# A change to a kernel

A Trainium2 kernel in raw Bass. Each change is traced through the code before it is run; then its result is given, and at the end why.

## The inputs

From the reference program:

~~~python
D_MODEL = 1024
BATCH = 1
SEQ = 256
DEPTH = 4
N_MIXERS = 3
HEAD_DIM = 64
N_HEADS = 12
MIX_WIDTH = N_HEADS * HEAD_DIM
N_MEM = 256
N_MEM_HEADS = 4
MEM_WIDTH = N_MEM_HEADS * HEAD_DIM
ROPE_DIM = HEAD_DIM // 4
ROPE_THETA = 500000.0
POS_OFFSET_RANGE = 8192
IDX_HEADS = 8
IDX_DIM = 64
TOPK_MAX = 256
QBLOCK_A = 64
DIL_PAIRS = ((128, 1), (512, 4), (2048, 16))
B_GROUP_HEADS = 4
B_V_DIM = MIX_WIDTH // B_GROUP_HEADS
MOBA_BLOCK = 256
MOBA_TOPK = 3
QBLOCK_C = 16
D_FF = -(-8 * D_MODEL // (3 * 256)) * 256
ALPHA = (2 * DEPTH) ** 0.25
BETA = (8 * DEPTH) ** -0.25
LN_EPS = 1e-5
WIDTH_A = 3 * MIX_WIDTH + IDX_HEADS * IDX_DIM + IDX_HEADS + IDX_DIM + MEM_WIDTH
WIDTH_BC = 3 * MIX_WIDTH + MEM_WIDTH
DEPTH_2 = 2
RW_HEADS = 8
RW_HEAD = 64
RW_DIM = RW_HEADS * RW_HEAD
RW_LORA_W = 64
RW_LORA_A = 64
RW_LORA_G = 128
RW_SPLITS = [RW_DIM, 2 * RW_DIM, 3 * RW_DIM, 3 * RW_DIM + RW_LORA_W,
             3 * RW_DIM + RW_LORA_W + RW_LORA_A]
SG_GROUPS = 4
SG_CHUNK = 128
def setup_inputs(seed=0):
    out = dict(first_inputs(seed))
    for name, value in second_inputs(seed + 1).items():
        if name != "x":
            out[name + "_2"] = value
    return out
def setup_inputs(seed=0):
    import zlib
    import numpy as np
    out = dict(_drawn_inputs(seed))
    spreads = {}
    factors = {'mem_ln_g': 8.0,
     'mem_ln_b': 5.239,
     'idx_kn_g': 6.04,
     'idx_kn_b': 8.0,
     'rw_w2_2': 8.0,
     'rw_a0_2': 2.786,
     'rw_k_k_2': 6.945,
     'rw_k_a_2': 4.851,
     'rw_gn_g_2': 8.0,
     'rw_gn_b_2': 8.0,
     'sg_ln_g_2': 8.0,
     'sg_ln_b_2': 8.0,
     'mla_q_norm_2': 8.0,
     'mla_kv_norm_2': 8.0,
     'moe_b_group_2': 8.0,
     'moe_b_expert_2': 8.0}
    for name, (base, spread) in spreads.items():
        noise = np.random.default_rng([zlib.crc32(name.encode()), seed]).standard_normal(out[name].shape)
        drawn = base * np.exp(spread * noise) if base else spread * noise
        out[name] = jnp.asarray(drawn.astype(out[name].dtype))
    for name, factor in factors.items():
        out[name] = (out[name] * factor).astype(out[name].dtype)
    return out
~~~

## The kernel

This version passes the check below. Parts that the changes do not touch are left out, as marked.

~~~python
import math
from contextlib import ExitStack, contextmanager
import numpy as np
import concourse.bass as bass
from concourse import mybir
ALU = mybir.AluOpType
ACT = mybir.ActivationFunctionType
AX = mybir.AxisListType
F32 = mybir.dt.float32
I32 = mybir.dt.int32
U32 = mybir.dt.uint32
P = 128
D = 1024
SEQ = 256
NT = SEQ // P
KD = D // P
MASKED = -1.0e30
# ... lines 18 to 45 left out
GROUPS, PER_GROUP = 4, 8
EXPERTS = GROUPS * PER_GROUP
MOE_FF = 512
TOGETHER = 4
ROUNDS = EXPERTS // TOGETHER
PIECES = 6 * TOGETHER
PLACES = P // TOGETHER
COLUMNS = EXPERTS
# ... lines 54 to 62 stand in the diff
FFN_HELD = 3
FIRST_LAYERS = DEPTH
SECOND_LAYERS = DEPTH_2
ROOTS = NT * (1 + 2 * FIRST_LAYERS + len(range(0, FIRST_LAYERS, 3)) + 3 * SECOND_LAYERS
              + 3 * len(range(0, SECOND_LAYERS, 2)) + len(range(1, SECOND_LAYERS, 2)))
# ... lines 68 to 85 left out
def router_const(name):
    lo = ROUTER_CONST + CONST_AT[name][0] - CONST_AT["numbers"][0]
    return slice(lo, lo + CONST_AT[name][1])
# ... lines 89 to 91 left out
        at, n = CONST_AT[name]
# ... lines 93 to 113 left out
    put("numbers", np.tile(np.arange(EXPERTS), (P, 1)))
    put("places", np.tile(np.arange(PLACES), (P, 1)))
# ... lines 116 to 124 left out
    def skip(self, k=1):
        self.n += k
    def next(self, k=1):
        self.n += k
        return self.value()
    def due(self):
        self.n += 1
        return self.turn is not None or self.n > 0
    def value(self):
        if self.turn is None:
            return self.n
        i, per = self.turn
        assert self.n > 0
        return i * per + self.n
@contextmanager
def rounds(eng, count, per):
    first = {t: t.n for t in per}
# ... lines 142 to 151 left out
def build(nc, A, out):
    ctx = ExitStack()
    with ctx:
        def sem(name):
            return ctx.enter_context(nc.semaphore(name))
        def psum(name, banks):
            return ctx.enter_context(nc.psum_tensor(name, [P, banks, 512], F32))
        ring = ctx.enter_context(nc.sbuf_tensor("ring", [P, RING, SLOT], F32))
# ... lines 160 to 163 left out
        ints = ctx.enter_context(nc.sbuf_tensor("ints", [P, 16 + SECOND_LAYERS], U32))
# ... lines 165 to 167 left out
        arena = ctx.enter_context(nc.sbuf_tensor("arena", [P, ARENA], F32))
        def at(offset, *dims):
            n = math.prod(dims)
            assert offset + n <= ARENA, (offset, dims)
            v = arena[:, offset:offset + n]
            if len(dims) == 1:
                return v
            names = "abcde"[:len(dims)]
            return v.rearrange(f"p ({' '.join(names)}) -> p {' '.join(names)}",
                               **dict(zip(names, dims)))
        xT = at(0, KD, SEQ)
        mixT = at(2048, KD, SEQ)
        memT = at(4096, KD, SEQ)
        PROJ = 6144
# ... lines 182 to 188 left out
        ATT = QKT + 21 * SEQ + NT * 512
        S1 = at(ATT, 2, NT, 1, SEQ)
        Pn = at(ATT + 3072, 2, NT, SEQ)
        PT = at(ATT + 4096, 2, NT, SEQ)
# ... lines 193 to 205 left out
        GATE = PROJ
        gates = at(GATE, NT, COLUMNS)
        logits36 = at(GATE + 80, NT, GROUPS + EXPERTS)
        picked = at(GATE + 160, NT, GROUPS, PER_GROUP)
        group_hot = at(GATE + 224, NT, GROUPS)
        group8 = at(GATE + 240, NT, 8)
        top8 = at(GATE + 256, NT, 8)
        router = at(GATE + 272, NT, 16)
        hot = at(GATE + 304, NT, EXPERTS)
        numbers = at(GATE + 368, EXPERTS)
        chosen = at(GATE + 400, NT, COLUMNS)
        place_of = at(GATE + 480, NT, COLUMNS)
        late_gates = at(GATE + 560, NT, EXPERTS)
        most = at(GATE + 624, 8)
        places = at(GATE + 640, PLACES)
        PAIR = GATE + 768
# ... lines 222 to 227 left out
        gathering = at(PAIR + 3840, NT, P)
        gated = at(PAIR + 4096, NT, P)
        moe_sum = at(2048, NT, D)
# ... lines 231 to 238 stand in the diff
        rw_G = at(RW + 2048, RW_HEADS, 4 * P)
# ... lines 240 to 269 left out
        latentT = at(2304, 4, SEQ)
# ... lines 271 to 276 stand in the diff
        bn = small[:, 32:56].rearrange("p (t f) -> p t f", t=NT)
# ... lines 278 to 289 left out
        lin = psum("lin", 4)
        trp = psum("trp", 2)
        sco = psum("sco", 2)
        slot_full = [sem(f"slot_full{s}") for s in range(RING + EXPERT_EXTRA)]
        slots_used = sem("slots_used")
        x_loaded, second_tile_loaded, input_loaded = sem("x_loaded"), sem("second_tile_loaded"), sem("input_loaded")
        proj_done = sem("proj_done")
# ... lines 297 to 312 left out
        selected, selection_used = sem("selected"), sem("selection_used")
        x_ordered = sem("x_ordered")
        pair_out, combined, y_added = sem("pair_out"), sem("combined"), sem("y_added")
        overflow_known = sem("overflow_known")
        rest_loaded = [sem(f"rest_loaded{n}") for n in range(SECOND_LAYERS)]
        rest_gate_up = [sem(f"rest_gate_up{n}") for n in range(SECOND_LAYERS)]
        rest_silu = [sem(f"rest_silu{n}") for n in range(SECOND_LAYERS)]
        rest_hidden = [sem(f"rest_hidden{n}") for n in range(SECOND_LAYERS)]
        rest_output = [sem(f"rest_output{n}") for n in range(SECOND_LAYERS)]
        rest_added = [sem(f"rest_added{n}") for n in range(SECOND_LAYERS)]
        gm_full, gm_done = sem("gm_full"), sem("gm_done")
        vec_for_pe, vec_for_act = sem("vec_for_pe"), sem("vec_for_act")
        act_for_pe, act_for_vec = sem("act_for_pe"), sem("act_for_vec")
        pe_for_act, pe_for_vec = sem("pe_for_act"), sem("pe_for_vec")
# ... lines 327 to 332 left out
        dve_step = sem("dve_step")
        root_asked, root_done = sem("root_asked"), sem("root_done")
        pool_step = sem("pool_step")
# ... lines 336 to 341 stand in the diff
            return [(t, k) for t in range(NT) for k in range(NT) if k <= t or not causal_pair]
        def logit_columns(t, causal_pair):
            lo = t * (P if causal_pair else SEQ)
            return slice(lo, lo + (P * (t + 1) if causal_pair else SEQ))
# ... lines 346 to 349 left out
        def cross_bank(h, b):
            return sco[:, b, 0:SEQ] if h == XA_HEADS - 1 else lin[:, 2 * ((h + 1) % 2) + b, 0:SEQ]
# ... lines 352 to 359 left out
        def _(sp):
            free = Tally(slots_used, ahead=RING)
            place = [0]
            def slot():
                if free.due():
                    sp.wait_ge(slots_used, free.value())
                s = place[0] % RING
                place[0] += 1
                return s
            def load(s, lo, hi, src):
                dst = ring[:, s, lo:hi]
                if len(src.shape) == 3:
                    dst = dst.rearrange("p (k n) -> p k n", k=src.shape[1])
                sp.dma_start(dst, src).then_inc(slot_full[s], 16)
            def load_chunk(w, c, n, per=4):
                K = w.shape[0]
                per = min(per, K // P)
                for k in range(0, K // P, per):
                    load(slot(), 0, per * n,
                         w[k * P:(k + per) * P, c:c + n].rearrange("(k p) n -> p k n", p=P))
# ... lines 380 to 382 left out
            def load_units_out(w):
                def halves(s, u, c):
                    for e in range(2):
                        src = w[384 * u + 192 * e:384 * u + 192 * e + 192, c:c + 512].rearrange("(j r) n -> r j n", r=64)
                        place_at = UNIT_ORDER.index(3 * u) % 4
                        dst = ring[64 * e:64 * e + 64, s, 512 * place_at:512 * (place_at + 3)].rearrange("p (j n) -> p j n", j=3)
# ... lines 389 to 413 left out
            def load_moe(layer):
                s = slot()
                v = ring[:, s, 0:KD * 36].rearrange("p (k n) -> p k n", k=KD)
                for lo, hi, name in ((0, GROUPS, "moe_w_group_2"), (GROUPS, 36, "moe_w_expert_2")):
                    sp.dma_start(v[:, :, lo:hi], A[name][layer].rearrange("(k p) n -> p k n", p=P)).then_inc(slot_full[s], 16)
                load(s, 512, 516, rows(A["moe_b_group_2"][layer]))
# ... lines 420 to 432 stand in the diff
                    for m, src in enumerate((src for part in same_parts for src in part), i * PIECES):
                        s = slots[m]
                        if m >= RING + EXPERT_EXTRA:
                            sp.wait_ge(slots_used, before + m - RING - EXPERT_EXTRA + 1)
                        elif s < RING:
                            sp.wait_ge(slots_used, before + (s - before) % RING - RING + 1)
# ... lines 439 to 444 left out
                with sp.If(overflow):
                    sp.wait_ge(slots_used, place[0])
                    with rounds(sp, EXPERTS, {t_added: 1}) as i:
                        sp.wait_ge(rest_added[layer], t_added.next())
                        for n, src in enumerate(pieces(i, "(k p) n -> p k n")):
                            dst = ring[:, n, :].rearrange("p (k n) -> p k n", k=src.shape[1])
                            sp.dma_start(dst, src).then_inc(rest_loaded[layer], 16)
# ... lines 452 to 489 left out
            for layer in range(SECOND_LAYERS):
# ... lines 491 to 522 left out
                else:
# ... lines 524 to 530 left out
                    for w in (A["mla_wq_b_2"][j], A["mla_wkv_b_2"][j]):
                        for k in range(2):
                            load(slot(), 0, w.shape[1], w[k * P:(k + 1) * P, :])
                    load_linear(A["mla_w_out_2"][j])
                load_ln(A["ln1_g_2"][layer], A["ln1_b_2"][layer])
                if layer == 0:
                    load(slot(), 0, SLOT, A["mem_2"][0].rearrange("(t p) d -> p t d", p=P))
# ... lines 538 to 545 stand in the diff
                load_moe(layer)
                if layer + 1 < SECOND_LAYERS:
                    load_chunk(A["xa_wkv_2"][layer + 1], 0, 512)
# ... lines 549 to 554 left out
        def _(pe):
            full = [Tally(s) for s in slot_full]
            place = [0]
            t_proj = Tally(proj_done, ahead=2)
# ... lines 559 to 571 left out
            t_vec, t_act = Tally(vec_for_pe), Tally(act_for_pe)
            tr_items = [0]
            lin_items = [0]
            pairs_done = [0]
            def slot(loads=1):
                s = place[0] % RING
                place[0] += 1
                pe.wait_ge(slot_full[s], full[s].next(16 * loads))
                return s
# ... lines 581 to 583 left out
            def mm(o, lhsT, rhs, start=True, stop=True):
                return nc.tensor.matmul(o, lhsT, rhs, start=start, stop=stop)
# ... lines 586 to 612 left out
            def even_lin():
                lin_items[0] += lin_items[0] % 2
# ... lines 615 to 643 left out
            def linear_chunk(srcT, K, n, after_each=None):
                kt = K // P
                per = min(4, kt)
                pair = 2 * (lin_items[0] % 2)
                lin_items[0] += 1
                if t_proj.due():
                    pe.wait_ge(proj_done, t_proj.value())
                for k0 in range(0, kt, per):
                    s = slot()
                    w = ring[:, s, 0:per * n].rearrange("p (k n) -> p k n", k=per)
                    for t in range(NT):
                        for k in range(per):
                            last = mm(lin[:, pair + t, 0:n], srcT[:, k0 + k, t * P:(t + 1) * P], w[:, k, :],
                                      start=k0 + k == 0, stop=k0 + k == kt - 1)
                        if t == NT - 1:
                            last.then_inc(slots_used, 1)
                        if after_each is not None:
                            after_each()
# ... lines 662 to 664 left out
            def next_memory_kv(between):
                even_lin()
                pair = 2 * (lin_items[0] % 2)
# ... lines 668 to 679 left out
            def transposes(pieces, free_slots=0):
# ... lines 681 to 684 left out
                for j, src in enumerate(pieces):
# ... lines 686 to 688 left out
                    elif free_slots:
                        ins.then_inc(slots_used, 1)
# ... lines 691 to 703 left out
            def cross_scores(h):
                if t_exp.due():
                    pe.wait_ge(exp_done, t_exp.value())
# ... lines 707 to 711 left out
            def cross_turn(h):
                pe.wait_ge(p_done, t_p.next())
                for t in range(NT):
                    for k in range(NT):
# ... lines 716 to 729 stand in the diff
                pairs_done[0] += count
                def logits(i):
                    j = base + i
                    parts, _, causal_pair = pairs[i]
# ... lines 734 to 756 left out
                def values(i):
                    j = base + i
                    _, v, causal_pair = pairs[i]
                    pe.wait_ge(pair_PT_done, 2 * j + 2)
                    if j >= 2:
                        pe.wait_ge(pair_stored, j - 1)
                    if i == 0 and banks_free is not None:
                        banks_free()
                    bank = lin[:, 2 + j % 2, :]
                    for at_column, weights in ((0, v), (SEQ, None)):
                        for k in range(NT):
                            c = turned_columns(k, causal_pair)
                            lo = at_column + SEQ - (c.stop - c.start)
                            for e in range(2):
                                last = mm(bank[64 * e:64 * e + 64, lo:at_column + SEQ], weights[e][k] if weights else ones[:, :],
                                          pair_PT[j % 2][:, e, c], start=k == 0, stop=k == NT - 1)
                    last.then_inc(pair_summed, 1)
# ... lines 774 to 1058 left out
            def mla():
# ... lines 1060 to 1065 left out
                def columns_of_heads(w, width, first, free_slots=0):
                    for c in range(2):
                        pair = pair_of_banks()
# ... lines 1069 to 1087 left out
                pair = pair_of_banks()
# ... lines 1089 to 1096 left out
                for c in range(2):
                    pair = pair_of_banks()
# ... lines 1099 to 1103 left out
                pe.wait_ge(vec_for_pe, t_vec.next())
# ... lines 1105 to 1114 left out
                first = attend_pairs(pairs)
                output_linear(mixT, stored={b: (pair_stored, first + 1 + b) for b in range(KD)})
            def memory_attention(layer):
                if layer == 0:
                    even_lin()
                    linear_columns(memT, 2, lambda: x_columns(1, 2))
                    linear(memT, D, D)
# ... lines 1122 to 1128 stand in the diff
                    for h in range(2):
                        cross_scores(h)
                linear_columns(xT, 2, None, first_scores)
                first = t_pv.n + 4
                for h in range(0, XA_HEADS, 2):
                    for n in range(2):
                        cross_turn(h + n)
                    if h == 0:
                        pe.wait_ge(proj_done, t_proj.n + 2)
# ... lines 1138 to 1160 stand in the diff
                mm(sco[:, 1, 64:64 + COLUMNS], every, chosen[:, 0, :], stop=False)
# ... lines 1162 to 1172 stand in the diff
                    parts = []
                    for _ in range(TOGETHER):
# ... lines 1175 to 1178 left out
                def gather():
                    pe.wait_ge(selected, t_selected.next())
                    for half in range(2):
                        for k in range(4):
                            for t in range(NT):
                                last = mm(trp[:, banks[half], k * P:(k + 1) * P], moe_x[:, t, half, k, :], gathering[:, t, :],
                                          start=t == 0, stop=t == NT - 1)
                        last.then_inc(tr_full, 1)
                def combine(t):
                    for n in range(2):
                        last = mm(lin[:, 2 * (1 - t) + n, :], spreadT[:, t, :], pair_y[:, n * 512:(n + 1) * 512])
                    last.then_inc(combined, 1)
                pe.wait_ge(x_ordered, layer + 1)
                gather()
                t_y.skip(NT)
                for i in range(ROUNDS):
                    pe.wait_ge(tr_done, t_columns.next(2))
                    for gate_or_up in range(2):
                        for half in range(2):
                            parts = expert_parts(4)
                            for k in range(4):
                                for r, wk in zip(expert_rows, parts):
                                    last = mm(sco[r, gate_or_up, :], rowsT[:, 4 * half + k, r], wk[:, k, :],
                                              start=half + k == 0, stop=half == 1 and k == 3)
                                    if k == 3:
                                        last.then_inc(slots_used, 1)
# ... lines 1205 to 1216 left out
                    pe.wait_ge(selected, t_selected.next())
                    for t in range(NT):
                        last = nc.tensor.transpose(trp[:, banks[1], t * P:(t + 1) * P], gated[:, t, :], ident[:, :])
                    last.then_inc(tr_full, 1)
# ... lines 1221 to 1226 stand in the diff
                        for f in range(2):
                            for n in range(2):
                                for r, wd in zip(expert_rows, parts):
                                    last = mm(lin[r, n, :], pair_hT[:, 2 * half + f, r], wd[:, f, n * 512:(n + 1) * 512],
                                              start=half + f == 0, stop=half + f == 2)
                                    if f + n == 2:
                                        last.then_inc(slots_used, 1)
# ... lines 1234 to 1244 left out
                pe.wait_ge(y_added, t_y.n)
# ... lines 1246 to 1404 left out
        def _(act):
# ... lines 1406 to 1415 left out
            def even_lin():
                lin_items[0] += lin_items[0] % 2
            def evacuate_linear(K, N, dst):
                evacuate_chunks(K, chunks_of(N), dst)
# ... lines 1420 to 1435 left out
            def tile_columns(dstT, t):
                for b in range(0, KD, 4):
                    evacuate_transposes(dstT[:, b:b + 4, t * P:(t + 1) * P])
            def columns(dstT):
                for t in range(NT):
                    tile_columns(dstT, t)
# ... lines 1442 to 1595 left out
            def evacuate_columns(dst, chunks, scale=1.0):
                for c in chunks:
                    act.wait_ge(slots_used, used.next(2))
                    pair = 2 * (lin_items[0] % 2)
# ... lines 1600 to 1603 left out
            def mla():
                def evacuate_full(dst, scale=1.0):
                    act.wait_ge(lin_full, t_lin.next())
                    pair = 2 * (lin_items[0] % 2)
# ... lines 1608 to 1612 left out
                    nc.scalar.activation(dst, src, ACT.Copy, scale=scale).then_inc(proj_done, 1)
# ... lines 1614 to 1628 left out
            def memory_attention(layer):
# ... lines 1630 to 1636 stand in the diff
                    cross_exponents(h)
                evacuate_columns(xa_qT, (1,), scale)
                for h in range(0, XA_HEADS, 2):
# ... lines 1640 to 1643 left out
                            cross_exponents(2 + n)
# ... lines 1645 to 1656 stand in the diff
                last.then_inc(act_for_vec, 1)
                banks = [tr_items[0] % 2, 1 - tr_items[0] % 2]
                def gathered():
                    for half in range(2):
                        act.wait_ge(tr_full, t_tr.next())
# ... lines 1662 to 1667 stand in the diff
                    used.skip(2 * TOGETHER)
                    act.wait_ge(tr_full, t_tr.next())
                    nc.scalar.activation(pair_hT.rearrange("p a b -> p (a b)"), trp[:, banks[0], :], ACT.Copy).then_inc(tr_done, 1)
                    act.wait_ge(tr_full, t_tr.next())
                    nc.scalar.activation(spreadT.rearrange("p a b -> p (a b)"), trp[:, banks[1], 0:NT * P], ACT.Copy).then_inc(tr_done, 1)
                    if i + 1 < ROUNDS:
                        gathered()
                    act.wait_ge(slots_used, used.next(2 * TOGETHER))
                    nc.scalar.activation(pair_y, lin[:, 0:2, :].rearrange("p a b -> p (a b)"), ACT.Copy).then_inc(pair_out, 1)
# ... lines 1677 to 1682 stand in the diff
                    with rounds(act, EXPERTS, {t_gate_up: 4}):
                        for f in range(4):
                            act.wait_ge(rest_gate_up[layer], t_gate_up.next())
                            nc.scalar.activation(rest_silu_g, sco[:, 0, 0:SEQ], ACT.Silu).then_inc(rest_silu[layer], 1)
            columns(xT)
            for layer in range(FIRST_LAYERS):
# ... lines 1689 to 1693 left out
                if layer == 0:
                    used.skip(1)
                    columns(memT)
                    act.wait_ge(vec_for_act, t_vec.next())
                    nc.scalar.activation(small[:, 0:32], small[:, 96:128], ACT.Sin).then_inc(act_for_vec, 1)
# ... lines 1699 to 1749 left out
            for layer in range(SECOND_LAYERS):
# ... lines 1751 to 1755 left out
                tile_columns(xT, 0)
                if layer == 0:
                    used.skip(1)
                    columns(memT)
# ... lines 1760 to 1766 stand in the diff
                    evacuate_columns(xa_kT, (0,))
                    used.skip(1)
                    columns(xT)
# ... lines 1770 to 1772 left out
        def _(pool):
# ... lines 1774 to 1782 left out
        def _(dve):
            used = Tally(slots_used)
            t_step = Tally(dve_step)
            t_proj = Tally(proj_done)
            t_act, t_pe = Tally(act_for_vec), Tally(pe_for_vec)
# ... lines 1788 to 1800 left out
            place = [0]
            def passed(n, loads=1):
                for _ in range(n):
                    ring_fill[place[0] % RING] += 16 * loads
                    place[0] += 1
                used.skip(n)
# ... lines 1807 to 2002 left out
            def spread(v, n):
                return v.unsqueeze(2).to_broadcast([P, v.shape[1], n])
# ... lines 2005 to 2022 left out
                def settle(ins):
                    ins.then_inc(dve_step, 1)
                    dve.wait_ge(dve_step, t_step.next())
# ... lines 2026 to 2227 left out
            def mla():
# ... lines 2229 to 2238 left out
                V.tensor_reduce(squares, mla_tmp, AX.X, ALU.add).then_inc(dve_step, 1)
# ... lines 2240 to 2248 left out
                dve.wait_ge(proj_done, t_proj.next())
# ... lines 2250 to 2255 left out
                dve.wait_ge(proj_done, t_proj.next())
# ... lines 2257 to 2260 left out
                        ins.then_inc(dve_step, 1)
                        dve.wait_ge(dve_step, t_step.next())
# ... lines 2263 to 2328 stand in the diff
                    ins = V.scalar_tensor_tensor(norm[:, t, :], e2[:, t, :], 1.0, total[:, t, :], ALU.add, ALU.mult)
                ins.then_inc(dve_step, 1)
                dve.wait_ge(dve_step, t_step.next())
                for t in tiles:
                    ins = V.reciprocal(first[:, t, :], norm[:, t, :])
                ins.then_inc(dve_step, 1)
                dve.wait_ge(dve_step, t_step.next())
                for t in tiles:
# ... lines 2337 to 2374 stand in the diff
                for i in range(ROUNDS):
                    dve.wait_ge(silu_done, t_silu.next())
                    dve.wait_ge(slots_used, used.next(4 * TOGETHER))
# ... lines 2378 to 2381 left out
                    if i == 0:
                        dve.wait_ge(overflow_known, layer + 1)
# ... lines 2384 to 2392 stand in the diff
                add_combined()
                dve.wait_ge(y_added, t_y.next(2))
                t_rest_silu, t_output, t_added = Tally(rest_silu[layer]), Tally(rest_output[layer]), Tally(rest_added[layer])
                with dve.If(overflow):
# ... lines 2397 to 2399 left out
                    with rounds(dve, EXPERTS, {t_rest_silu: 4, t_output: 1, t_added: 1}) as i:
                        for f in range(4):
                            dve.wait_ge(rest_silu[layer], t_rest_silu.next())
                            V.tensor_tensor(rest_hT[:, f, :], rest_silu_g, sco[:, 0, SEQ:2 * SEQ], ALU.mult).then_inc(rest_hidden[layer], 1)
# ... lines 2404 to 2408 left out
                        ins.then_inc(rest_added[layer], 1)
# ... lines 2410 to 2415 stand in the diff
                    for h in range(2):
# ... lines 2417 to 2438 left out
            V.tensor_copy(pos_f, ints[:, 0:NT].bitcast(I32)).then_inc(dve_step, 1)
# ... lines 2440 to 2527 left out
            for layer in range(SECOND_LAYERS):
# ... lines 2529 to 2532 left out
                passed(4)
                add_and_normalise(ALPHA_2)
# ... lines 2535 to 2542 stand in the diff
                moe(layer)
# ... lines 2544 to 2567 left out
~~~

## The check

Each version is built for the chip and then run in the instruction-level simulator with its race detector on. The run must end, and the outputs must be finite and agree with the reference within bounds. A version can fail by a data race, a semaphore race, a deadlock, NaN or inf, wrong values, a read of memory that it has not written, or a refusal by the build. The simulator fills memory that was never written with NaN and refuses most reads of bytes that still belong to an earlier tile.

## Change 1, to the kernel above

~~~diff
--- before.py
+++ after.py
@@ -54,9 +54,9 @@
 RING = 12
 SLOT = 2048
 EXPERT_EXTRA = 6
-def expert_slots(first):
-    early = [(first + s) % RING for s in range(RING - 2)]
-    late = [(first + s) % RING for s in range(RING - 2, RING)]
+def expert_slots(first, held):
+    early = [(first + s) % RING for s in range(RING - held)]
+    late = [(first + s) % RING for s in range(RING - held, RING)]
     cycle = early + [RING + s for s in range(EXPERT_EXTRA)] + late
     return [cycle[m % len(cycle)] for m in range(ROUNDS * PIECES)]
 FFN_UNITS = D_FF // (2 * P)
@@ -231,8 +231,8 @@
         moe_x = at(PAIR + 4352, NT, 2, 4, P)
         EXTRA = PAIR + 4352 + NT * D
         extra = at(EXTRA, EXPERT_EXTRA, SLOT)
-        rest_silu_g = at(EXTRA, SEQ)
-        rest_hT = at(EXTRA + 512, 4, SEQ)
+        rest_silu_g = at(EXTRA + 2 * SLOT, SEQ)
+        rest_hT = at(EXTRA + 2 * SLOT + 512, 4, SEQ)
         p_ab = at(PROJ, NT, AB_IN)
         RW = PROJ + NT * AB_IN
         rwT = at(RW, 4, 4, P)
@@ -271,6 +271,8 @@
         xa_v = at(PROJ, NT, D)
         xa_qT = at(PROJ + 2048, KD, SEQ)
         xa_kT = at(16128, KD, SEQ)
+        xa_late_v = at(PROJ + 2048 + 25 * SEQ, NT, 512)
+        kept_v = x[:, 0, :].rearrange("p (t n) -> p t n", t=NT)
         root_in, root_out, root_power = roots[:, 0:2, :], roots[:, 2:4, :], roots[:, 4, :]
         rope_cos = small[:, 0:16].rearrange("p (t f) -> p t f", t=NT)
         rope_sin = small[:, 16:32].rearrange("p (t f) -> p t f", t=NT)
@@ -336,6 +338,10 @@
         out_written = sem("out_written")
         def slot_rows(s):
             return ring[:, s, :] if s < RING else extra[:, s - RING, :]
+        def values_ahead(layer):
+            return layer + 1 < SECOND_LAYERS
+        def held_slots(layer):
+            return 4 if values_ahead(layer) else 2
         def kind_of(layer):
             return layer % 3
         def key_blocks(causal_pair):
@@ -420,13 +426,15 @@
                 load(s, 516, 548, rows(A["moe_b_expert_2"][layer]))
                 lo, hi = CONST_AT[ROUTER_PARTS[0]][0], sum(CONST_AT[ROUTER_PARTS[-1]])
                 load(s, ROUTER_CONST, ROUTER_CONST + hi - lo, A["consts"][:, lo:hi])
+                if values_ahead(layer):
+                    load_chunk(A["xa_wkv_2"][layer + 1], D + 512, 512)
                 def pieces(e, order):
                     for name in ("moe_w_gate_2", "moe_w_up_2"):
                         for k in range(2):
                             yield A[name][layer, e, k * 512:(k + 1) * 512, :].rearrange(order, p=P)
                     for f in range(2):
                         yield A["moe_w_down_2"][layer, e, f * 256:(f + 1) * 256, :].rearrange(order, p=P)
-                slots = expert_slots(place[0])
+                slots = expert_slots(place[0], held_slots(layer))
                 before = place[0]
                 for i in range(ROUNDS):
                     same_parts = zip(*[pieces(i * TOGETHER + n, "(p k) n -> p k n") for n in range(TOGETHER)])
@@ -538,8 +546,7 @@
                 if layer == 0:
                     load_linear(A["xa_wkv_2"][layer])
                 else:
-                    for c in (D, D + 512):
-                        load_chunk(A["xa_wkv_2"][layer], c, 512)
+                    load_chunk(A["xa_wkv_2"][layer], D, 512)
                 load_linear(A["xa_wq_2"][layer])
                 load_linear(A["xa_wo_2"][layer])
                 load_ln(A["ln2_g_2"][layer], A["ln2_b_2"][layer])
@@ -716,14 +723,17 @@
                         last = nc.tensor.transpose(trp[:, h % 2, k * SEQ + t * P:k * SEQ + (t + 1) * P],
                                                    Pn[:, h % 2, t, k * P:(k + 1) * P], ident[:, :])
                 last.then_inc(pt_full, 1)
-            def cross_values(h):
+            def cross_values(h, layer):
                 pe.wait_ge(pt_done, t_pt.next())
                 for b in range(2):
                     if t_pv.due():
                         pe.wait_ge(pv_done, t_pv.value())
                     for k in range(NT):
-                        last = mm(cross_bank(h, b), xa_v[:, k, 256 * h + P * b:256 * h + P * b + P], PT[:, h % 2, k, :],
-                                  start=k == 0, stop=k == NT - 1)
+                        if layer and h >= 2:
+                            v = xa_late_v[:, k, 256 * (h - 2) + P * b:256 * (h - 2) + P * b + P]
+                        else:
+                            v = xa_v[:, k, 256 * h + P * b:256 * h + P * b + P]
+                        last = mm(cross_bank(h, b), v, PT[:, h % 2, k, :], start=k == 0, stop=k == NT - 1)
                     last.then_inc(pv_full, 1)
             def attend_pairs(pairs, between=None, banks_free=None):
                 base, count = pairs_done[0], len(pairs)
@@ -1122,7 +1132,6 @@
                 else:
                     next_memory_kv(lambda: x_columns(1, 2))
                     pe.wait_ge(y_taken, t_taken.n)
-                    linear_chunk(memT, D, 512)
                 await_transposes()
                 def first_scores():
                     pe.wait_ge(proj_done, t_proj.n + 1)
@@ -1138,23 +1147,43 @@
                         for n in range(2):
                             cross_scores(2 + n)
                     for n in range(2):
-                        cross_values(h + n)
+                        cross_values(h + n, layer)
                 output_linear(mixT, stored={b: (pv_done, first + b + 1) for b in range(KD)})
+            def next_values():
+                even_lin()
+                pair = 2 * (lin_items[0] % 2)
+                lin_items[0] += 1
+                if t_proj.due():
+                    pe.wait_ge(proj_done, t_proj.value())
+                for half in range(2):
+                    w = ring[:, slot(), :].rearrange("p (k n) -> p k n", k=4)
+                    for t in range(NT):
+                        for k in range(4):
+                            ins = mm(lin[:, pair + t, :], memT[:, 4 * half + k, t * P:(t + 1) * P], w[:, k, :],
+                                     start=half + k == 0, stop=half == 1 and k == 3)
+                            if t == 1 and k == 3:
+                                ins.then_inc(slots_used, 1)
+                            yield
             def moe(layer):
                 await_transposes()
                 s = slot(5)
+                values_left = next_values() if values_ahead(layer) else iter(())
+                def values(n):
+                    for _ in range(n):
+                        next(values_left, None)
                 w = ring[:, s, 0:KD * 36].rearrange("p (k n) -> p k n", k=KD)
                 for t in range(NT):
                     if t == 1:
+                        values(4)
                         x_columns(1, 1)
                         await_transposes(1)
-                    o = sco[:, 0, t * 64:t * 64 + 36]
+                    o = sco[:, t, 0:36]
                     for k in range(KD):
                         if t == 1 and k == 4:
                             await_transposes()
                         mm(o, xT[:, k, t * P:(t + 1) * P], w[:, k, :], start=k == 0, stop=False)
-                    last = mm(o, ring[:, s, router_const("one")], ring[:, s, 512:548], start=False)
-                last.then_inc(pe_for_vec, 1)
+                    mm(o, ring[:, s, router_const("one")], ring[:, s, 512:548], start=False).then_inc(pe_for_vec, 1)
+                values(3)
                 pe.wait_ge(vec_for_pe, t_vec.next())
                 earlier, every = ring[:, s, router_const("earlier")], ring[:, s, router_const("all")]
                 mm(sco[:, 1, 0:COLUMNS], earlier, chosen[:, 0, :])
@@ -1162,11 +1191,12 @@
                 mm(sco[:, 1, 64:64 + COLUMNS], earlier, chosen[:, 1, :], start=False)
                 mm(sco[:, 1, 128:128 + COLUMNS], every, chosen[:, 0, :], stop=False)
                 mm(sco[:, 1, 128:128 + COLUMNS], every, chosen[:, 1, :], start=False).then_inc(slots_used, 1)
+                values(9)
                 banks = [tr_items[0] % 2, 1 - tr_items[0] % 2]
                 t_columns = Tally(tr_done)
                 t_columns.skip(tr_items[0])
                 expert_rows = [slice(n * PLACES, (n + 1) * PLACES) for n in range(TOGETHER)]
-                slots = expert_slots(place[0])
+                slots = expert_slots(place[0], held_slots(layer))
                 place[0] += ROUNDS * PIECES
                 next_slot = iter(slots)
                 def expert_parts(k):
@@ -1221,6 +1251,8 @@
                     if i:
                         pe.wait_ge(y_added, t_y.next())
                         t_y.skip(1)
+                    elif values_ahead(layer):
+                        pe.wait_ge(proj_done, t_proj.n + 2)
                     pe.wait_ge(tr_done, t_columns.next())
                     for half in range(2):
                         parts = expert_parts(2)
@@ -1630,7 +1662,7 @@
                 even_lin()
                 if layer == 0:
                     evacuate_columns(xa_kT, range(2))
-                evacuate_linear(D, D, xa_v)
+                evacuate_linear(D, D if layer == 0 else 512, xa_v)
                 scale = (D // XA_HEADS) ** -0.5
                 evacuate_columns(xa_qT, (0,), scale)
                 for h in range(2):
@@ -1645,12 +1677,13 @@
                     for n in range(2):
                         cross_outputs(h + n)
             def moe(layer):
-                used.skip(1)
-                for t in range(NT):
+                for t in range(NT):
+                    tile_columns(xT, t)
                     last = nc.scalar.activation(moe_x[:, t, :, :, :], x[:, t, :].rearrange("p (h f k) -> p h k f", h=2, k=4), ACT.Copy)
                 last.then_inc(x_ordered, 1)
-                act.wait_ge(vec_for_act, t_vec.next())
-                for t in range(NT):
+                used.skip(1)
+                for t in range(NT):
+                    act.wait_ge(vec_for_act, t_vec.next())
                     nc.scalar.activation(hot[:, t, 0:GROUPS], logits36[:, t, 0:GROUPS], ACT.Exp, bias=router[:, t, 8:9],
                                          accum_out=router[:, t, 9:10])
                     last = nc.scalar.activation(router[:, t, 11:12], router[:, t, 10:11], ACT.Exp)
@@ -1662,6 +1695,13 @@
                         nc.scalar.activation(rowsT[:, 4 * half:4 * half + 4, :].rearrange("p a b -> p (a b)"), trp[:, banks[half], :],
                                              ACT.Copy).then_inc(tr_done, 1)
                 gathered()
+                if values_ahead(layer):
+                    even_lin()
+                    act.wait_ge(slots_used, used.next(2))
+                    act.wait_ge(y_added, NT)
+                    lin_items[0] += 1
+                    proj_items[0] += 1
+                    nc.scalar.activation(kept_v, lin[:, 0:2, :], ACT.Copy).then_inc(proj_done, 1)
                 for i in range(ROUNDS):
                     act.wait_ge(slots_used, used.next(2 * TOGETHER))
                     nc.scalar.activation(pair_silu, sco[:, 0, :], ACT.Silu).then_inc(silu_done, 1)
@@ -1677,6 +1717,9 @@
                     if i == 0:
                         act.wait_ge(overflow_known, layer + 1)
                         overflow = act.value_load(ints[0:1, 16 + layer:17 + layer], min_val=0, max_val=1)
+                if values_ahead(layer):
+                    act.wait_ge(proj_done, proj_items[0])
+                    nc.scalar.activation(xa_late_v, kept_v, ACT.Copy).then_inc(act_for_vec, 1)
                 tr_items[0] += 4 * ROUNDS
                 t_gate_up = Tally(rest_gate_up[layer])
                 with act.If(overflow):
@@ -1760,7 +1803,6 @@
                 tile_columns(xT, 1)
                 memory_attention(layer)
                 used.skip(4 + 1)
-                columns(xT)
                 moe(layer)
                 if layer + 1 < SECOND_LAYERS:
                     even_lin()
@@ -2263,66 +2305,39 @@
                 ins.then_inc(vec_for_pe, 1)
                 t_proj.skip(2 + 2 + 2)
                 attend_pairs([causal] * (MLA_HEADS // 2), range(KD))
-            def route():
+            def route(layer):
                 s = own_slot(5)
+                places_known = used.n
+                if values_ahead(layer):
+                    passed(2)
+                    t_proj.skip(1)
                 V.memset(group8, MASKED)
+                V.memset(router, 0.0)
                 V.tensor_copy(numbers, ring[:, s, router_const("numbers")])
-                V.tensor_copy(places, ring[:, s, router_const("places")])
-                dve.wait_ge(pe_for_vec, t_pe.next())
-                V.tensor_copy(logits36, sco[:, 0, 0:128].rearrange("p (t n) -> p t n", t=NT)[:, :, 0:36])
-                V.memset(router, 0.0).then_inc(dve_step, 1)
-                dve.wait_ge(dve_step, t_step.next())
-                V.tensor_copy(group8[:, :, 0:GROUPS], logits36[:, :, 0:GROUPS]).then_inc(dve_step, 1)
-                dve.wait_ge(dve_step, t_step.next())
-                tiles = range(NT)
-                for t in tiles:
-                    ins = V.max(top8[:, t, :], group8[:, t, :])
-                ins.then_inc(dve_step, 1)
-                dve.wait_ge(dve_step, t_step.next())
-                for t in tiles:
+                def settle(ins):
+                    ins.then_inc(dve_step, 1)
+                    dve.wait_ge(dve_step, t_step.next())
+                settle(V.tensor_copy(places, ring[:, s, router_const("places")]))
+                for t in range(NT):
+                    dve.wait_ge(pe_for_vec, t_pe.next())
+                    V.tensor_copy(group8[:, t, 0:GROUPS], sco[:, t, 0:GROUPS])
+                    settle(V.tensor_copy(logits36[:, t, :], sco[:, t, 0:36]))
+                    settle(V.max(top8[:, t, :], group8[:, t, :]))
                     V.tensor_scalar(router[:, t, 8:9], top8[:, t, 0:1], -1.0, None, ALU.mult)
-                    ins = V.max_index(ints[:, 8 * t:8 * t + 8], top8[:, t, :], group8[:, t, :])
-                ins.then_inc(dve_step, 1)
-                dve.wait_ge(dve_step, t_step.next())
-                for t in tiles:
-                    ins = V.tensor_copy(router[:, t, 0:1], ints[:, 8 * t:8 * t + 1])
-                ins.then_inc(dve_step, 1)
-                dve.wait_ge(dve_step, t_step.next())
-                for t in tiles:
-                    ins = V.tensor_scalar(group_hot[:, t, :], numbers[:, 0:GROUPS], router[:, t, 0:1], 1.0, ALU.is_equal, ALU.subtract)
-                ins.then_inc(dve_step, 1)
-                dve.wait_ge(dve_step, t_step.next())
-                ins = V.tensor_scalar(group_hot, group_hot, -MASKED, None, ALU.mult)
-                ins.then_inc(dve_step, 1)
-                dve.wait_ge(dve_step, t_step.next())
-                for t in tiles:
-                    ins = V.tensor_tensor(picked[:, t, :, :], logits36[:, t, GROUPS:36].rearrange("p (g e) -> p g e", g=GROUPS),
-                                          spread(group_hot[:, t, :], PER_GROUP), ALU.add)
-                ins.then_inc(dve_step, 1)
-                dve.wait_ge(dve_step, t_step.next())
-                experts = [picked[:, t, :, :].rearrange("p g e -> p (g e)") for t in tiles]
-                for t in tiles:
-                    ins = V.max(top8[:, t, :], experts[t])
-                ins.then_inc(dve_step, 1)
-                dve.wait_ge(dve_step, t_step.next())
-                for t in tiles:
-                    ins = V.max_index(ints[:, 8 * t:8 * t + 8], top8[:, t, :], experts[t])
-                ins.then_inc(dve_step, 1)
-                dve.wait_ge(dve_step, t_step.next())
-                for t in tiles:
-                    ins = V.tensor_copy(router[:, t, 0:2], ints[:, 8 * t:8 * t + 2])
-                ins.then_inc(dve_step, 1)
-                for t in tiles:
-                    ins = V.tensor_tensor(router[:, t, 10:11], top8[:, t, 1:2], top8[:, t, 0:1], ALU.subtract)
-                ins.then_inc(vec_for_act, 1)
-                dve.wait_ge(dve_step, t_step.next())
-                for t in tiles:
-                    ins = V.tensor_scalar(chosen[:, t, 0:EXPERTS], numbers, router[:, t, 0:1], None, ALU.is_equal)
-                ins.then_inc(dve_step, 1)
-                dve.wait_ge(dve_step, t_step.next())
-                for t in tiles:
+                    settle(V.max_index(ints[:, 8 * t:8 * t + 8], top8[:, t, :], group8[:, t, :]))
+                    settle(V.tensor_copy(router[:, t, 0:1], ints[:, 8 * t:8 * t + 1]))
+                    settle(V.tensor_scalar(group_hot[:, t, :], numbers[:, 0:GROUPS], router[:, t, 0:1], 1.0, ALU.is_equal, ALU.subtract))
+                    settle(V.scalar_tensor_tensor(picked[:, t, :, :], spread(group_hot[:, t, :], PER_GROUP), -MASKED,
+                                                  logits36[:, t, GROUPS:36].rearrange("p (g e) -> p g e", g=GROUPS), ALU.mult, ALU.add))
+                    experts = picked[:, t, :, :].rearrange("p g e -> p (g e)")
+                    settle(V.max(top8[:, t, :], experts))
+                    V.tensor_tensor(router[:, t, 10:11], top8[:, t, 1:2], top8[:, t, 0:1], ALU.subtract).then_inc(vec_for_act, 1)
+                    settle(V.max_index(ints[:, 8 * t:8 * t + 8], top8[:, t, :], experts))
+                    settle(V.tensor_copy(router[:, t, 0:2], ints[:, 8 * t:8 * t + 2]))
+                    settle(V.tensor_scalar(chosen[:, t, 0:EXPERTS], numbers, router[:, t, 0:1], None, ALU.is_equal))
                     ins = V.scalar_tensor_tensor(chosen[:, t, 0:EXPERTS], numbers, router[:, t, 1:2], chosen[:, t, 0:EXPERTS], ALU.is_equal, ALU.add)
                 ins.then_inc(vec_for_pe, 1)
+                tiles = range(NT)
                 dve.wait_ge(act_for_vec, t_act.next())
                 e2, total, norm, first, second = [router[:, :, c:c + 1] for c in (11, 9, 12, 13, 14)]
                 for t in tiles:
@@ -2337,38 +2352,42 @@
                     ins = V.tensor_tensor(second[:, t, :], first[:, t, :], e2[:, t, :], ALU.mult)
                 ins.then_inc(dve_step, 1)
                 dve.wait_ge(dve_step, t_step.next())
-                for t in tiles:
+                dve.wait_ge(slots_used, places_known)
+                V.tensor_reduce(most[:, 0:1], sco[:, 1, 128:128 + EXPERTS], AX.X, ALU.max)
+                for t in range(NT):
+                    ins = V.tensor_copy(place_of[:, t, :], sco[:, 1, 64 * t:64 * t + COLUMNS])
+                settle(ins)
+            def gate_columns():
+                first, second = [router[:, :, c:c + 1] for c in (13, 14)]
+                for t in range(NT):
                     V.tensor_scalar(hot[:, t, :], numbers, router[:, t, 0:1], first[:, t, :], ALU.is_equal, ALU.mult)
                     ins = V.tensor_scalar(gates[:, t, 0:EXPERTS], numbers, router[:, t, 1:2], second[:, t, :], ALU.is_equal, ALU.mult)
                 ins.then_inc(dve_step, 1)
                 dve.wait_ge(dve_step, t_step.next())
-                for t in tiles:
-                    V.tensor_tensor(gates[:, t, 0:EXPERTS], gates[:, t, 0:EXPERTS], hot[:, t, :], ALU.add)
-                dve.wait_ge(slots_used, used.n)
-                V.tensor_reduce(most[:, 0:1], sco[:, 1, 128:128 + EXPERTS], AX.X, ALU.max)
-                for t in range(NT):
-                    ins = V.tensor_copy(place_of[:, t, :], sco[:, 1, 64 * t:64 * t + COLUMNS])
+                for t in range(NT):
+                    ins = V.tensor_tensor(gates[:, t, 0:EXPERTS], gates[:, t, 0:EXPERTS], hot[:, t, :], ALU.add)
                 ins.then_inc(dve_step, 1)
                 dve.wait_ge(dve_step, t_step.next())
             def check_overflow(layer):
                 V.tensor_scalar(ints[0:1, 16 + layer:17 + layer], most[0:1, 0:1], float(PLACES), None, ALU.is_gt).then_inc(overflow_known, 1)
             def moe(layer):
-                route()
-                def select(first):
-                    for dst, weight in ((gathering, chosen), (gated, gates)):
-                        for t in range(NT):
-                            for j in range(TOGETHER):
-                                column = slice(first + j, first + j + 1)
-                                ins = V.tensor_scalar(dst[:, t, PLACES * j:PLACES * j + PLACES], places, place_of[:, t, column],
-                                                      weight[:, t, column], ALU.is_equal, ALU.mult)
-                        ins.then_inc(selected, 1)
+                route(layer)
+                def select(first, dst, weight):
+                    for t in range(NT):
+                        for j in range(TOGETHER):
+                            column = slice(first + j, first + j + 1)
+                            ins = V.tensor_scalar(dst[:, t, PLACES * j:PLACES * j + PLACES], places, place_of[:, t, column],
+                                                  weight[:, t, column], ALU.is_equal, ALU.mult)
+                    ins.then_inc(selected, 1)
                 def add_combined():
                     for t in (1, 0):
                         dve.wait_ge(combined, t_combined.next())
                         dve.wait_ge(y_added, t_y.next())
                         V.tensor_tensor(moe_sum[:, t, :], moe_sum[:, t, :], lin[:, 2 * (1 - t):2 * (1 - t) + 2, :].rearrange("p a b -> p (a b)"),
                                         ALU.add).then_inc(y_added, 1)
-                select(0)
+                select(0, gathering, chosen)
+                gate_columns()
+                select(0, gated, gates)
                 check_overflow(layer)
                 for t in (1, 0):
                     V.tensor_scalar(moe_sum[:, t, :], x[:, t, :], ALPHA_2, None, ALU.mult).then_inc(y_added, 1)
@@ -2384,9 +2403,10 @@
                         overflow = dve.value_load(ints[0:1, 16 + layer:17 + layer], min_val=0, max_val=1)
                     if i + 1 < ROUNDS:
                         dve.wait_ge(selection_used, t_selection.next())
-                        select((i + 1) * TOGETHER)
+                        select((i + 1) * TOGETHER, gathering, chosen)
+                        select((i + 1) * TOGETHER, gated, gates)
                 t_selection.skip(1)
-                for s in expert_slots(place[0]):
+                for s in expert_slots(place[0], held_slots(layer)):
                     if s < RING:
                         ring_fill[s] += 16
                 place[0] += ROUNDS * PIECES
@@ -2410,6 +2430,7 @@
                     dve.wait_ge(rest_added[layer], t_added.next())
                 if layer + 1 < SECOND_LAYERS:
                     passed(2)
+                    dve.wait_ge(act_for_vec, t_act.next())
                 s = own_slot(2)
                 rstd = []
                 for t in range(NT):
@@ -2535,8 +2556,8 @@
                 if layer == 0:
                     passed(1 + 4)
                     t_proj.skip(2)
-                passed(4 + 4)
-                t_proj.skip(2 + 2)
+                passed(4 + 4 if layer == 0 else 2 + 4)
+                t_proj.skip(2 + 2 if layer == 0 else 1 + 2)
                 cross_attention()
                 passed(4)
                 add_and_normalise(ALPHA_2)
~~~

### Trace

1. Hunks in order.
- `expert_slots(first, held)`: the held-back slot count becomes a parameter.
- `rest_silu_g`, `rest_hT` move by 2*SLOT inside `extra`.
- New names: `xa_late_v` (arena), `kept_v` (alias of `x[:, 0, :]`).
- `values_ahead`, `held_slots` (4 or 2).
- SP: the `D + 512` value chunk of the next layer is loaded in `load_moe`; layer 1 later loads only `D`.
- PE: `cross_values` reads `xa_late_v` for h >= 2 in layer 1; its second `linear_chunk` goes.
- PE `next_values` generator; logits to `sco[:, t, 0:36]`, one `pe_for_vec` per tile; a `proj_done` wait in round 0.
- ACT: `xa_v` evacuation narrows; `tile_columns` moves into `moe`; `vec_for_act` is waited per tile; `kept_v` is written, later copied to `xa_late_v`.
- DVE: `route` runs per tile; `gate_columns` is split out; `select` is split; new `act_for_vec` wait; changed skips.

2. Slot order. SP loads router, value half 0, value half 1, so `before` is two higher. The last four places are ln2, router and two values, at offsets 8, 9, 10, 11. With held 4 the cycle is 8 early + 6 extra + 4 late = 18, equal to `RING + EXPERT_EXTRA`. Piece 0 waits `before - 11`, piece 7 `before - 4`, the place just before ln2. Piece 14 (offset 8) waits `before - 3`, ln2 itself; piece 17 waits `before`; piece 18 waits `before + 1`. PE computes its list after `values(9)`, and DVE after `passed(2)`, so all three share the same base. Layer 1 keeps held 2.

3. Generator count. There are 2 halves x 2 tiles x 4 k = 16 yields; `values` takes 4 + 3 + 9 = 16. The first half's `slots_used` increment is on step 8, the first of `values(9)`, after the router's increment on `every, chosen[:, 1, :]`. Could a value slot be counted before the router? No: PE issues them in order, and the skill's TensorE page says matmuls complete in program order. DVE's `places_known = used.n`, taken before `passed(2)`, therefore still means the router.

4. PSUM `lin`. After `even_lin` the pair is banks 0 and 1. Steps 1 to 4 touch only bank 0, after tile 0's logits; bank 1 is first written in `values(3)`, after `x_columns(1, 1)` and tile 1's logits. Can the residual of cross attention still sit in those banks? Under either the tile-major or chunk-major layout, bank 0 feeds tile 0 and bank 1 feeds tile 0 or 1, each normalised before its transpose. Round 0's down projection writes banks 0 and 1; `pe.wait_ge(proj_done, t_proj.n + 2)` with `ahead=2` equals all items so far, the new one included. `combine(1)` follows. Closed.

5. PSUM `sco`. Tile 0 logits are in bank 0, tile 1 in bank 1, so DVE reading tile 0 does not meet PE writing tile 1. PE's counting matmuls into bank 1 wait on `vec_for_pe`, which follows DVE's read of `sco[:, 1, 0:36]`. Gate/up overwrite both banks after `gather`, which waits on `selected`, which follows the settled `place_of` copy and the earlier `most` reduction.

6. Does `kept_v` destroy x tile 0 too early? Readers are the PE transposes (before the logits), ACT's `moe_x` copy and DVE's `ALPHA_2` product. `gathered()` is behind PE's `x_ordered` wait, and `act.wait_ge(y_added, NT)` covers both products; the flag applies only to layer 0, so 2 is the first two increments. DVE rewrites x after `dve.wait_ge(act_for_vec, t_act.next())`, one increment for one wait. ACT's own read-back is guarded by `proj_done, proj_items[0]`.

7. Can that wait block? DVE reaches the products after routing and the two selects; these need the exponents, issued on ACT before `gathered()`. DVE needs nothing from round 0 there. PE's gate/up matmuls may proceed meanwhile and its down stage waits for ACT. No cycle.

8. Router per tile. Two `pe_for_vec` increments meet two waits; two `vec_for_act` increments meet two waits. `router[:, t, 8:9]` is written before settled later DVE instructions, then column 10 raises `vec_for_act`; ACT writes 9 and 11 while DVE writes 0 and 1. `group_hot` is 0 or -1, times `-MASKED` gives 0 or -1e30, added to logits: the same value as before. Both tensor inputs start at partition 0. `router` and `numbers` are ordered before use by `settle` on `places`.

9. `gate_columns` uses columns 13 and 14, settled in `route`; `gates` is settled before `select(0, gated, gates)`. The order of `selected` remains gathering, then gated.

10. Addresses. PAIR = 6912, EXTRA = 13312, so `extra` spans 13312..25600. `xa_late_v` = 6144 + 2048 + 6400 = 14592..15616, in extra slots 0 and 1. ACT writes it after the last round's `slots_used` wait, so those weights are consumed. `rest_silu_g` is now 17408..17664 and `rest_hT` 17920..18944, clear of `xa_late_v`. `xa_kT` is 16128..18176; its chunk 0 ends at 17152, so the evacuation after `moe` misses the rest buffers.

11. Does `xa_late_v` survive layer 1's MLA and the first cross heads? `Pn` = ATT + 3072 must not meet `xa_kT`, so ATT is at least 15104. At 15104, `S1` (15104..16128) would overlap `xa_late_v`; at 15616 it would not. QKT, the users of `S1` and MLA's buffers are left out. The size does equal an `NT * 512` block, which suggests the one before ATT, but nothing printed settles it. This stays an open risk.

12. Layer 1 cross attention. The load is one chunk (2 slots): DVE `passed(2 + 4)`, `t_proj.skip(1 + 2)`, ACT evacuates width 512. PE and ACT both lose one `lin` item, so q chunks swap pairs together. `cross_values` runs after `proj_done, t_proj.n + 2`, so either parity is evacuated first. `output_linear`'s choice of banks under odd parity is left out. `passed` and `t_proj.skip(1)` in `route` account for the moved chunk. In the next layer, extras overwrite `xa_late_v` only after SP's waits reach the output linear's slots.

13. Weighing. Counts, banks and lifetimes agree wherever printed. The riskiest new access is `kept_v` over x tile 0, closed by `act.wait_ge(y_added, NT)` and DVE's `act_for_vec` wait. The remaining doubt is the place of `xa_late_v` against unseen buffers, and output-linear parity; either would give wrong values or a race. The forecast is a pass.

Verdict before the run: it passes the check (chance of passing: 68 in 100).

### Result

The version passed the check. It also gave the right result on a Trainium2 chip.

## Why change 1 passed

A near version failed with a data race:

~~~text
RaceCondition: Single-core race (core 0)
WRITE(arena) without proper synchronization with prior op WRITE(arena) which is DVE instruction #996, but this WRITE is only synchronized with DVE instructions through #994.
Prior Instruction I-13657 : DVE Memset wait:S[slot_full8]>=496 out=[dt.float32@arena_set+6384:[[25600, 128], [1, 16]]] mode=Const constant=4048155338 
Current Instruction I-13662 : DVE TensorCopy wait:S[pe_for_vec]>=65 out=[dt.float32@arena_set+6384:[[25600, 128], [1, 4]]] in=[dt.float32@sco_set:[[1024, 128], [1, 4]]] 
~~~

From that version to this one:

~~~diff
--- before.py
+++ after.py
@@ -1192,4 +1192,5 @@
                 mm(sco[:, 1, 128:128 + COLUMNS], every, chosen[:, 0, :], stop=False)
                 mm(sco[:, 1, 128:128 + COLUMNS], every, chosen[:, 1, :], start=False).then_inc(slots_used, 1)
+                values(9)
                 banks = [tr_items[0] % 2, 1 - tr_items[0] % 2]
                 t_columns = Tally(tr_done)
@@ -1218,5 +1219,4 @@
                         last = mm(lin[:, 2 * (1 - t) + n, :], spreadT[:, t, :], pair_y[:, n * 512:(n + 1) * 512])
                     last.then_inc(combined, 1)
-                values(9)
                 pe.wait_ge(x_ordered, layer + 1)
                 gather()
@@ -2315,8 +2315,8 @@
                 V.memset(router, 0.0)
                 V.tensor_copy(numbers, ring[:, s, router_const("numbers")])
-                V.tensor_copy(places, ring[:, s, router_const("places")])
                 def settle(ins):
                     ins.then_inc(dve_step, 1)
                     dve.wait_ge(dve_step, t_step.next())
+                settle(V.tensor_copy(places, ring[:, s, router_const("places")]))
                 for t in range(NT):
                     dve.wait_ge(pe_for_vec, t_pe.next())
~~~

The place that could most easily break is the start of `route`. `V.memset(group8, MASKED)` fills the whole buffer, and then `V.tensor_copy(group8[:, t, 0:GROUPS], sco[:, t, 0:GROUPS])` rewrites part of it on the same engine.

The line that orders them is `settle(V.tensor_copy(places, ring[:, s, router_const("places")]))`. It increments `dve_step` and waits before the tile loop, so the memsets and constant copies issued before it are covered.

The near version had that copy without `settle`. It also ran `values(9)` only after PE had computed `slots = expert_slots(place[0], held_slots(layer))`, so PE's list started one place too low; that is a second difference, which this message does not concern. The message names exactly this pair: memset I-13657 and TensorCopy I-13662, both at `arena_set+6384`, which is GATE + 240 = 6144 + 240, `group8`. The copy waited only on `pe_for_vec`, which follows the PE's logits and not the memset. The detector found it synchronized through DVE #994, while the memset is #996.

Before the change, `V.memset(router, 0.0).then_inc(dve_step, 1)` and its wait stood between the two writes.

The rule comes from the message: two writes of the same bytes by DVE need a wait or an explicit drain between them, since queue order does not count. The VectorE page supports it for read-after-write only.

The trace in hindsight. The forecast was right. The deciding line appears at the end of step 8, where `settle` on `places` orders `router` and `numbers`; `group8`, the buffer the near version raced on, is not named there, so the real risk is closed only in part. The recount agrees: `extra` spans 13312 to 25600, `xa_late_v` 14592 to 15616, and the printed waits for pieces 0 to 18 run from `before - 11` to `before + 1`. Step 11 rested on the left-out position of QKT and guessed at the block before ATT; step 12 on the left-out bank choice of `output_linear`; step 4 on the unprinted normalisation layout. The pass shows no conflict or wrong value from these in the run, and the chip's result was right too.

To carry over. When a batched sequence is rewritten per tile and a memset loses the increment and wait that followed it, check that a completion wait still stands between the whole-buffer memset and the first partial overwrite on the same Vector queue.
